# A change to a kernel

A Trainium2 kernel in Tile for eight cores. Each change is traced through the code before it is run; then its result is given, and at the end why.

## The inputs

From the reference program:

~~~python
D_MODEL = 2048
BATCH = 1
SEQ = 256
DEPTH = 1
N_BRANCH = 4
BRANCH_W = D_MODEL // 4
FOX_HEADS = 8
FOX_HD = BRANCH_W // FOX_HEADS
Q_BLOCK = 128
CONV_W = BRANCH_W
CONV_K = 31
GLA_HEADS = 4
GLA_DK = BRANCH_W // 2
GLA_DV = BRANCH_W
GLA_HK = GLA_DK // GLA_HEADS
GLA_HV = GLA_DV // GLA_HEADS
GLA_RANK = 16
GLA_TEMP = 16.0
GLA_CHUNK = 16
POOL_GROUPS = 4
POOL_GW = BRANCH_W // POOL_GROUPS
POOL_WINDOWS = (2, 4, 8, 16)
D_FF = 5632
FFN_K = 3
EPS = 1e-6
IN_SIZES = (BRANCH_W, BRANCH_W, BRANCH_W, FOX_HEADS,
            2 * CONV_W,
            GLA_DK, GLA_DK, GLA_DV, GLA_RANK, GLA_DV,
            BRANCH_W,
            N_BRANCH * D_MODEL)
D_IN = sum(IN_SIZES)
kernel_name = "hybrid_fox_conformer_gla_pool_block"
_first_inputs = setup_float32
_narrow_inputs = setup_float32
~~~

The reference program's inputs, by name, type and shape, before any split over the cores:

~~~text
x: bfloat16 [1, 256, 2048]
norm1_g: bfloat16 [1, 2048]
w_in: bfloat16 [1, 2048, 12824]
fox_fb: bfloat16 [1, 8]
fox_qg: bfloat16 [1, 64]
fox_kg: bfloat16 [1, 64]
conv_dw: bfloat16 [1, 31, 512]
conv_db: bfloat16 [1, 512]
conv_ln_g: bfloat16 [1, 512]
conv_ln_b: bfloat16 [1, 512]
gla_wa: bfloat16 [1, 16, 256]
gla_ba: bfloat16 [1, 256]
gla_og: bfloat16 [1, 512]
pool_w: bfloat16 [1, 4, 128, 128]
pool_scale: bfloat16 [1, 512]
gate_b: bfloat16 [1, 8192]
w_branch: bfloat16 [1, 4, 512, 2048]
w_out: bfloat16 [1, 2048, 2048]
norm2_g: bfloat16 [1, 2048]
ffn_up: bfloat16 [1, 2048, 11264]
ffn_dw: bfloat16 [1, 3, 11264]
ffn_db: bfloat16 [1, 11264]
ffn_down: bfloat16 [1, 5632, 2048]
~~~

## The kernel

This version passes the check below.

~~~python
import numpy as np
import ml_dtypes
import concourse.bass as bass
from concourse import mybir
ALL = ("core_a", "core_b", "hbm")
PAIR = ("core_a", "core_b")
ACTF = mybir.ActivationFunctionType
ALU = mybir.AluOpType
AX = mybir.AxisListType
BF = mybir.dt.bfloat16
F32 = mybir.dt.float32
EPS = 1e-6
R8 = [list(range(8))]
def input_shard_spec():
    return {
        "fox_fb": (None, ALL),
        "conv_dw": (None, None, ALL),
        "conv_db": (None, ALL),
        "gla_wa": (None, None, PAIR),
        "gla_ba": (None, PAIR),
        "gla_og": (None, ALL),
        "w_branch": (None, None, None, ALL),
        "w_out": (None, None, ALL),
        "norm2_g": (None, ALL),
        "ffn_down": (None, None, ALL),
    }
def _consts():
    bf = ml_dtypes.bfloat16
    i = np.arange(128)
    ident = np.eye(128)
    ident2 = (i[:, None] % 64 == np.arange(64)[None, :]).astype(np.float64)
    blk = (i[:, None] // 64 == i[None, :] // 64).astype(np.float64)
    cmask = np.where(i[None, :] <= i[:, None], 0.0, -1e30)
    masks = np.zeros((128, 8, 128))
    for lv in range(1, 8):
        b = 2**lv
        h = b // 2
        masks[:, lv - 1, :] = (
            (i[:, None] // b == i[None, :] // b) & (i[:, None] % b < h) & (i[None, :] % b >= h)
        )
    masks[:, 7, :] = np.eye(128)
    c = np.concatenate([ident, blk, cmask, ident2, masks.reshape(128, 1024)], axis=1).astype(bf)
    pm = np.zeros((4, 128, 3, 128))
    for g, w in enumerate((2, 4, 8, 16)):
        m = np.zeros((256, 256))
        for t in range(256):
            lo = max(t + 1 - w, 0)
            m[lo : t + 1, t] = 1.0 / (t + 1 - lo)
            m[t, t] -= 1.0
        pm[g, :, 0] = m[:128, :128]
        pm[g, :, 1] = m[:128, 128:]
        pm[g, :, 2] = m[128:, 128:]
    return c, pm.reshape(4, 128, 384).astype(bf)
def kernel(tc, ins, outs):
    nc = tc.nc
    V, A, P, T = nc.vector, nc.scalar, nc.gpsimd, nc.tensor
    cst, pmat = _consts()
    cst_d = nc.inline_tensor(cst, name="cst_tab")
    pm_d = nc.inline_tensor(pmat, name="pool_tab")
    win = ins["w_in"]
    x = ins["x"]
    out = outs[0]
    sp = nc.sync.partition_id()
    gp = nc.gpsimd.partition_id()
    with (
        tc.sbuf_pool(name="keep", bufs=1) as kp,
        tc.sbuf_pool(name="ring", bufs=8) as ring,
        tc.sbuf_pool(name="work", bufs=2) as wk,
        tc.psum_pool(name="pmm", bufs=4) as pmm,
        tc.psum_pool(name="psm", bufs=4) as psm,
    ):
        def mm(shape=(128, 512), dt=F32):
            return pmm.tile(list(shape), dt, tag="mm", name="mmt")
        def sm(shape=(128, 512), dt=F32):
            return psm.tile(list(shape), dt, tag="sm", name="smt")
        def chunk(cols=256):
            return ring.tile([128, 16, cols], BF, tag="w", name="wchunk")
        def keep(shape, dt, name, tag=None):
            return kp.tile(list(shape), dt, name=name, tag=tag or name)
        def wt(shape, dt, name, bufs=6):
            kb = int(np.prod(shape[1:])) * (4 if dt == F32 else 2)
            kb = max(64, kb)
            return wk.tile(list(shape), dt, name=name, tag=f"w{kb}", bufs=bufs)
        cs = keep([128, 1472], BF, "cs")
        ident, blk, cmask, ident2 = cs[:, 0:128], cs[:, 128:256], cs[:, 256:384], cs[:, 384:448]
        masks = cs[:, 448:1472]
        xt = keep([128, 2, 2048], BF, "xt", "t8")
        for h in range(2):
            nc.sync.dma_start(out=xt[:, h, :], in_=x[0, h * 128 : (h + 1) * 128, :])
        A.dma_start(out=cs[:, 0:448], in_=cst_d[:, 0:448])
        rowsA = keep([16, 128], BF, "rowsA")
        A.dma_start(out=rowsA[:], in_=ins["norm1_g"][0].rearrange("(k c) -> k c", c=128))
        epsc = keep([128, 1], F32, "epsc")
        V.memset(epsc[:], EPS)
        A.preload_act_table_set("natural_log_exp_and_others")
        ones_bf = keep([128, 128], BF, "ones_bf")
        V.memset(ones_bf[:], 1.0)
        lnones = keep([128, 128], BF, "lnones")
        V.memset(lnones[:], 1.0 / 512.0)
        ones_f = keep([128, 256], F32, "ones_f")
        V.memset(ones_f[:], 1.0)
        u2 = keep([128, 288], BF, "u2")
        V.memset(u2[:, 0:32], 0.0)
        V.memset(u2[:, 284:288], 0.0)
        inflight = []
        pace = [5.5]
        def wdma(dst, src, cost):
            d = nc.sync.dma_start(out=dst, in_=src)
            tot, dep = cost, None
            for prev, pc in reversed(inflight):
                tot += pc
                if tot > pace[0]:
                    dep = prev
                    break
            if dep is not None:
                tc.add_manual_dep(
                    d.ins, dep.ins.name,
                    mybir.DependencyInfo(mybir.DependencyClass.Sync, mybir.DependencyReason.DATA),
                    reason="pace weight loads",
                )
            inflight.append((d, cost))
        def kpc(src):
            return src.rearrange("(k p) c -> p k c", p=128)
        def wcols(dst, c0, n):
            wdma(dst, kpc(win[0, :, bass.ds(c0, n)]), max(0.9, n * (0.0228 if n < 256 else 0.0123)))
        def whalves(dst, src, n):
            for kh in range(2):
                wdma(dst[:, kh * 8 : kh * 8 + 8, :], kpc(src(kh * 1024)), n * 0.00615)
        C1 = chunk()
        pr = sp // 2
        wcols(C1[:, :, 192:208], 3592, 16)
        wcols(C1[:, :, 224:225], sp + 1536, 1)
        wcols(C1[:, :, 128:192], sp * 64 + 3608, 64)
        wcols(C1[:, :, 0:64], pr * 64 + 2568, 64)
        wcols(C1[:, :, 64:128], pr * 64 + 2824, 64)
        V.memset(C1[:, :, 208:224], 0.0)
        C0 = chunk()
        C2 = keep([128, 16, 256], BF, "C2", "t12")
        wcols(C0[:, :, 192:256], sp * 64 + 2056, 64)
        wcols(C0[:, :, 128:192], sp * 64 + 1544, 64)
        wcols(C2[:, :, 0:64], sp * 64 + 3080, 64)
        wcols(C2[:, :, 64:128], pr * 256 - sp * 64 + 3144, 64)
        wcols(C0[:, :, 0:64], sp * 64, 64)
        wcols(C0[:, :, 64:128], sp * 64 + 512, 64)
        wdma(cs[:, 448:1472], cst_d[:, 448:1472], 0.8)
        wcols(C2[:, :, 128:192], sp * 64 + 1024, 64)
        wcols(C2[:, :, 192:256], sp * 64 + 4120, 64)
        Wg = [chunk() for _ in range(4)]
        for n in range(4):
            whalves(Wg[n], lambda k, n=n: win[0, k : k + 1024, bass.ds(sp * 256 + (4632 + n * 2048), 256)], 256)
        wb = chunk()
        wbv = ins["w_branch"][0].rearrange("n (k p) c -> p (n k) c", p=128)
        for kh in range(2):
            wdma(wb[:, kh * 8 : kh * 8 + 8, :], wbv[:, kh * 8 : kh * 8 + 8, :], 1.57)
        wo = chunk()
        whalves(wo, lambda k: ins["w_out"][0, k : k + 1024, :], 256)
        up = ins["ffn_up"]
        pace[0] = 5.0
        WU = []
        for s in range(2):
            w = chunk()
            whalves(w, lambda k, s=s: up[0, k : k + 1024, bass.ds(sp * 704 + s * 5632, 256)], 256)
            WU.append(w)
        for kh in range(2):
            for s in range(2):
                w = ring.tile([128, 8, 384], BF, tag="w", name="wchunk")
                wdma(w[:], kpc(up[0, kh * 1024 : kh * 1024 + 1024, bass.ds(sp * 704 + (256 + s * 5632), 384)]), 2.36)
                WU.append(w)
        wl = keep([128, 16, 128], BF, "wl", "t12")
        for s in range(2):
            wdma(wl[:, :, s * 64 : s * 64 + 64], kpc(up[0, :, bass.ds(sp * 704 + (640 + s * 5632), 64)]), 1.46)
        dnw = ins["ffn_down"][0].rearrange("(r k) c -> k r c", r=8)
        WD = []
        for c in range(3):
            w = chunk()
            for s in range(2):
                i = c * 2 + s
                n = 128 if i < 5 else 64
                wdma(w[0:n, s * 8 : s * 8 + 8, :], dnw[i * 128 : i * 128 + n], 1.6)
            WD.append(w)
        rowsB = keep([32, 128], BF, "rowsB")
        V.memset(rowsB[:], 0.0)
        rowsC = keep([8, 16, 128], BF, "rowsC", "t4c")
        P.memset(rowsC[:], 0.0)
        wa2 = keep([16, 128], BF, "wa2")
        P.dma_start(out=wa2[:, 0:64], in_=ins["gla_wa"][0])
        P.dma_start(out=wa2[:, 64:128], in_=ins["gla_wa"][0])
        P.dma_start(out=rowsB[20:21, 0:64], in_=ins["gla_ba"][:, :])
        P.dma_start(out=rowsB[20:21, 64:128], in_=ins["gla_ba"][:, :])
        P.dma_start(out=rowsB[0:15, :], in_=ins["conv_dw"][0, 0:30, :].rearrange("(j two) c -> j (two c)", two=2))
        P.dma_start(out=rowsB[15:16, 0:64], in_=ins["conv_dw"][0, 30:31, :])
        P.dma_start(out=rowsB[16:17, 0:64], in_=ins["conv_db"][:, :])
        P.dma_start(out=rowsB[17:18, 0:64], in_=ins["gla_og"][:, :])
        P.dma_start(out=rowsC[0:4, 15, :], in_=ins["pool_scale"][0].rearrange("(k c) -> k c", c=128))
        A.dma_start(out=rowsB[19:20, 0:64], in_=ins["fox_qg"][:, :])
        A.dma_start(out=rowsB[19:20, 64:128], in_=ins["fox_kg"][:, :])
        A.dma_start(out=rowsB[21:22, 96:97], in_=ins["fox_fb"][:, :])
        pw = keep([128, 4, 128], BF, "pw")
        P.dma_start(out=pw[:], in_=ins["pool_w"][0].rearrange("g p c -> p g c"))
        pm = keep([128, 3, 128], BF, "pm")
        P.dma_start(
            out=pm[:], in_=pm_d[bass.ds(gp // 2, 1), :, :].rearrange("o p (b c) -> (o p) b c", b=3)
        )
        xown = keep([128, 2, 256], BF, "xown")
        P.dma_start(out=xown[:], in_=x[0, :, bass.ds(gp * 256, 256)].rearrange("(h p) c -> p h c", p=128))
        P.dma_start(
            out=rowsC[0:2, 8:12, :],
            in_=ins["gate_b"][0].rearrange("(n d) -> n d", n=4)[:, bass.ds(gp * 256, 256)].rearrange(
                "n (k c) -> k n c", c=128
            ),
        )
        P.dma_start(out=rowsC[0:4, 12, :], in_=ins["conv_ln_g"][0].rearrange("(k c) -> k c", c=128))
        P.dma_start(out=rowsC[0:4, 13, :], in_=ins["conv_ln_b"][0].rearrange("(k c) -> k c", c=128))
        P.dma_start(out=rowsC[0:2, 14, :], in_=ins["norm2_g"][0].rearrange("(k c) -> k c", c=128))
        for s in range(2):
            P.dma_start(
                out=rowsC[0:5, 3 * s : 3 * s + 3, :],
                in_=ins["ffn_dw"][0, :, bass.ds(gp * 704 + s * 5632, 640)].rearrange("k (i c) -> i k c", c=128),
            )
            P.dma_start(
                out=rowsC[5:6, 0:3, s * 64 : s * 64 + 64],
                in_=ins["ffn_dw"][0:1, :, bass.ds(gp * 704 + (640 + s * 5632), 64)],
            )
            P.dma_start(
                out=rowsC[0:5, 6 + s, :],
                in_=ins["ffn_db"][0, bass.ds(gp * 704 + s * 5632, 640)].rearrange("(k c) -> k c", c=128),
            )
            P.dma_start(
                out=rowsC[5:6, 6, s * 64 : s * 64 + 64], in_=ins["ffn_db"][0:1, bass.ds(gp * 704 + (640 + s * 5632), 64)]
            )
        G = {}
        for nm in ("conv", "fox", "pool", "gla"):
            G[nm] = keep([128, 8, 256], BF, "G" + nm)
        Gy = [keep([128, 8, 256], BF, f"Gy{h}") for h in range(2)]
        Gx = [keep([128, 8, 258], BF, f"Gx{h}") for h in range(2)]
        Gg = [[keep([128, 8, 256], BF, f"Gg{i}") for i in range(3)], [G["conv"], G["fox"], G["pool"]]]
        Gf = Gy
        shared = [G[nm][:] for nm in G] + [g[:] for g in Gy + Gx + Gg[0]]
        with (
            tc.collective(replica_groups=R8, shared_outs=shared, sems=16) as cc,
            tc.manual_schedule(engines={mybir.EngineType.PE, mybir.EngineType.Activation, mybir.EngineType.DVE}),
        ):
            nsem = [0]
            def gather(dst, src):
                s = cc.sems[nsem[0]]
                nsem[0] += 1
                inc = cc.remote_dma_broadcast_einops(dst, src, remote_sem=s, repeat="R p f -> S p R f")
                cc.wait_inc(s, 16, acquire=[dst])
            wps = sm((128, 128))
            def warm(n):
                for _ in range(n):
                    T.matmul(wps[:], lhsT=ones_bf[:], rhs=ones_bf[:], start=True, stop=True)
            warm(44)
            ss1 = keep([128, 4], F32, "ss1")
            rs1 = keep([128, 2], F32, "rs1")
            g1 = keep([128, 16], F32, "g1")
            xn = [keep([128, 2048], BF, "junk", "t4a"), keep([128, 2048], BF, "junk2", "t4b")]
            groups = [(0, 4, V), (4, 7, A), (7, 10, V), (10, 13, A), (13, 16, V)]
            tps = {}
            for n, (k0, k1, eng) in enumerate(groups):
                t = (mm if n < 4 else sm)((128, 4, 256), BF)
                for kt in range(k0, k1):
                    tps[kt] = (t[:, kt - k0, :], eng)
            for h in range(2):
                j = xn[h]
                A.activation(out=j[:, 0:1024], in_=xt[:, h, 0:1024], func=ACTF.Square, accum_out=ss1[:, 2 * h : 2 * h + 1])
                V.scalar_tensor_tensor(
                    out=j[:, 1024:2048], in0=xt[:, h, 1024:2048], scalar=1.0, in1=xt[:, h, 1024:2048],
                    op0=ALU.mult, op1=ALU.mult, accum_out=ss1[:, 2 * h + 1 : 2 * h + 2],
                )
                V.tensor_tensor(
                    out=rs1[:, h : h + 1], in0=ss1[:, 2 * h : 2 * h + 1], in1=ss1[:, 2 * h + 1 : 2 * h + 2], op=ALU.add
                )
                A.activation(out=rs1[:, h : h + 1], in_=rs1[:, h : h + 1], func=ACTF.Ln, scale=1.0 / 2048, bias=epsc[:])
                A.activation(out=rs1[:, h : h + 1], in_=rs1[:, h : h + 1], func=ACTF.Exp, scale=-0.5)
                if h == 0:
                    tgA = sm((128, 16), BF)
                    T.transpose(tgA[:, 0:16], rowsA[:], ident[0:16, 0:16])
                    V.tensor_copy(g1[:], tgA[:, 0:16])
                for q in range(2):
                    V.tensor_scalar(
                        out=j[:, q * 1024 : q * 1024 + 1024], in0=xt[:, h, q * 1024 : q * 1024 + 1024],
                        scalar1=rs1[:, h : h + 1], scalar2=None, op0=ALU.mult,
                    )
                for kt in range(16):
                    T.transpose(
                        tps[kt][0][:, h * 128 : (h + 1) * 128], xn[h][:, kt * 128 : (kt + 1) * 128], ident
                    )
                if h == 0:
                    warm(30)
            hT = keep([128, 16, 256], BF, "hT")
            for kt in range(16):
                src, eng = tps[kt]
                if eng is V:
                    V.tensor_scalar(out=hT[:, kt, :], in0=src, scalar1=g1[:, kt : kt + 1], scalar2=None, op0=ALU.mult)
                else:
                    A.activation(out=hT[:, kt, :], in_=src, func=ACTF.Copy, scale=g1[:, kt : kt + 1])
            def proj(dst, w, c0, n):
                for kt in range(16):
                    T.matmul(dst, lhsT=w[:, kt, c0 : c0 + n], rhs=hT[:, kt, :], start=kt == 0, stop=kt == 15)
            prm = keep([128, 32], F32, "prm")
            prb = keep([128, 16], BF, "prb")
            prc = keep([128, 16, 8], F32, "prc")
            def col(i, a=0, b=128):
                return prm[a:b, i : i + 1]
            def colc(s, i, a=0, b=128):
                return prc[a:b, s, i : i + 1]
            z4 = mm((128, 256))
            proj(z4[0:97, :], C1, 128, 97)
            gaT = wt([16, 256], BF, "gaT")
            A.activation(out=gaT[:], in_=z4[64:80, :], func=ACTF.Copy)
            tgB = sm((128, 32), BF)
            T.transpose(tgB[:, 0:32], rowsB[:], ident[0:32, 0:32])
            V.tensor_copy(prm[:], tgB[:, 0:32])
            V.tensor_copy(prb[:], tgB[:, 0:16])
            xg = sm((128, 256))
            T.matmul(xg[:], lhsT=wa2[:], rhs=gaT[:], start=True, stop=True)
            z2 = mm((128, 256))
            proj(z2[:], C1, 0, 128)
            dwd = keep([128, 16, 64], BF, "dwd")
            P.tensor_tensor(
                out=dwd[:],
                in0=ident2.unsqueeze(1).broadcast_to([128, 16, 64]),
                in1=prb[:].unsqueeze(2).broadcast_to([128, 16, 64]),
                op=ALU.mult,
            )
            def logsig(dst, src, bias, m):
                A.activation(out=dst, in_=src, func=ACTF.Abs, bias=bias)
                A.activation(out=dst, in_=dst, func=ACTF.Exp, scale=-1.0)
                A.activation(out=dst, in_=dst, func=ACTF.Ln, bias=1.0)
                if bias is None or isinstance(bias, float):
                    V.tensor_scalar(out=m, in0=src, scalar1=0.0, scalar2=None, op0=ALU.min)
                else:
                    V.tensor_scalar(out=m, in0=src, scalar1=bias, scalar2=0.0, op0=ALU.add, op1=ALU.min)
                V.tensor_tensor(out=dst, in0=m, in1=dst, op=ALU.subtract)
            gx = wt([128, 256], F32, "gx")
            gmin = wt([128, 256], F32, "gmin")
            logsig(gx[:], xg[:], col(20), gmin[:])
            Bc = keep([128, 256], F32, "Bc")
            V.tensor_tensor_scan(Bc[:], ones_f[:], gx[:], 0.0, op0=ALU.mult, op1=ALU.add)
            qq = keep([128, 256], BF, "qq")
            kk = keep([128, 256], BF, "kk")
            for hf in range(2):
                A.activation(out=qq[hf * 64 : hf * 64 + 64, :], in_=z2[0:64, :], func=ACTF.Copy, scale=0.125)
                A.activation(out=kk[hf * 64 : hf * 64 + 64, :], in_=z2[64:128, :], func=ACTF.Copy)
            Dl = keep([128, 4, 256], F32, "Dl", "t4a")
            for lv in range(8, 0, -1):
                hf, j = (lv - 1) // 4, (lv - 1) % 4
                b = 2**lv
                h = b // 2
                ps = slice(hf * 64, hf * 64 + 64)
                v3 = Bc[ps, :].rearrange("p (n b) -> p n b", b=b)
                d3 = Dl[ps, j, :].rearrange("p (n b) -> p n b", b=b)
                rf = v3[:, :, h - 1 : h].broadcast_to([64, 256 // b, h])
                V.tensor_tensor(out=d3[:, :, 0:h], in0=rf, in1=v3[:, :, 0:h], op=ALU.subtract)
                V.tensor_tensor(out=d3[:, :, h:b], in0=v3[:, :, h:b], in1=rf, op=ALU.subtract)
            z1 = mm((128, 256))
            proj(z1[:], C0, 128, 128)
            ce = wt([64, 256], F32, "ce")
            cmin = wt([64, 256], F32, "cmin")
            logsig(ce[:], z1[64:128, :], 0.0, cmin[:])
            A.activation(out=ce[:], in_=ce[:], func=ACTF.Exp)
            V.tensor_tensor(out=u2[0:64, 30:286], in0=z1[0:64, :], in1=ce[:], op=ALU.mult)
            V.tensor_copy(u2[64:128, 29:285], u2[0:64, 30:286])
            vt = [keep([128, 256], BF, f"vt{h}") for h in range(2)]
            def vproj(c0, c1):
                for h in range(2):
                    zt = mm((128, 128))
                    for kt in range(16):
                        T.matmul(
                            zt[:, 0 : c1 - c0], lhsT=hT[:, kt, h * 128 : (h + 1) * 128], rhs=C2[:, kt, c0:c1],
                            start=kt == 0, stop=kt == 15,
                        )
                    A.activation(out=vt[h][:, c0:c1], in_=zt[:, 0 : c1 - c0], func=ACTF.Copy)
            vproj(0, 128)
            E3 = keep([128, 3, 4, 256], BF, "E3", "t8")
            Ee, QE, KE = E3[:, 0], E3[:, 1], E3[:, 2]
            A.activation(out=Ee, in_=Dl[:], func=ACTF.Exp, scale=1.0 / 16)
            V.tensor_tensor(out=QE, in0=Ee, in1=qq[:].unsqueeze(1).broadcast_to([128, 4, 256]), op=ALU.mult)
            V.tensor_tensor(out=KE, in0=Ee, in1=kk[:].unsqueeze(1).broadcast_to([128, 4, 256]), op=ALU.mult)
            lz = keep([97, 256], F32, "lz")
            zmin = wt([128, 256], F32, "zmin")
            logsig(lz[:], z4[0:97, :], col(21, 0, 97), zmin[0:97, :])
            cv = sm((64, 256))
            for j in range(16):
                T.matmul(cv[:], lhsT=dwd[:, j, :], rhs=u2[:, 2 * j : 2 * j + 256], start=j == 0, stop=j == 15)
            mconv = keep([64, 256], BF, "mconv")
            A.activation(out=mconv[:], in_=cv[:], func=ACTF.Identity, bias=col(16, 0, 64))
            gather(G["conv"][0:64], mconv[:])
            ats = []
            for tb in range(2):
                tsl = slice(tb * 128, tb * 128 + 128)
                at = wt([128, 8, 128], BF, "at", bufs=2)
                for hf in range(2):
                    ap_ = sm((128, 4, 128))
                    ps = slice(hf * 64, hf * 64 + 64)
                    for j in range(4):
                        if hf == 1 and j == 3:
                            T.matmul(ap_[:, j, :], lhsT=kk[ps, tsl], rhs=qq[ps, tsl], start=True, stop=True)
                        else:
                            T.matmul(ap_[:, j, :], lhsT=KE[ps, j, tsl], rhs=QE[ps, j, tsl], start=True, stop=True)
                    V.tensor_tensor(
                        out=at[:, hf * 4 : hf * 4 + 4, :],
                        in0=ap_[:],
                        in1=masks[:, hf * 512 : hf * 512 + 512].rearrange("p (l t) -> p l t", l=4),
                        op=ALU.mult,
                    )
                ats.append(at)
            ax = sm((128, 128))
            T.matmul(ax[:], lhsT=KE[64:128, 3, 0:128], rhs=QE[64:128, 3, 128:256], start=True, stop=True)
            atx = wt([128, 128], BF, "atx")
            A.activation(out=atx[:], in_=ax[:], func=ACTF.Copy)
            z0 = mm((128, 256))
            proj(z0[:], C0, 0, 128)
            sq0 = wt([128, 256], BF, "sq0")
            A.activation(out=sq0[:], in_=z0[:], func=ACTF.Square)
            sr = keep([64, 256], F32, "sr")
            A.activation(out=sr[:], in_=lz[0:64, :], func=ACTF.Exp)
            V.tensor_tensor(out=sr[:], in0=z4[0:64, :], in1=sr[:], op=ALU.mult)
            nfc = keep([1, 256], F32, "nfc")
            V.tensor_tensor_scan(nfc[:], ones_f[0:1, :], lz[96:97, :], 0.0, op0=ALU.mult, op1=ALU.subtract)
            sps = sm((128, 256))
            T.matmul(sps[:], lhsT=blk, rhs=sq0[:], start=True, stop=True)
            frs = wt([128, 256], F32, "frs")
            A.activation(out=frs[:], in_=sps[:], func=ACTF.Ln, scale=1.0 / 64, bias=epsc[:])
            A.activation(out=frs[:], in_=frs[:], func=ACTF.Exp, scale=-0.5)
            qg8 = keep([64, 1], F32, "qg8")
            V.tensor_scalar(out=qg8[:], in0=col(19, 0, 64), scalar1=0.125, scalar2=None, op0=ALU.mult)
            qn = keep([64, 256], BF, "qn")
            kn = keep([64, 256], BF, "kn")
            V.scalar_tensor_tensor(out=qn[:], in0=z0[0:64, :], scalar=qg8[:], in1=frs[0:64, :], op0=ALU.mult, op1=ALU.mult)
            V.scalar_tensor_tensor(
                out=kn[:], in0=z0[64:128, :], scalar=col(19, 64, 128), in1=frs[64:128, :], op0=ALU.mult, op1=ALU.mult
            )
            oT = sm((128, 256))
            for tb in range(2):
                tsl = slice(tb * 128, tb * 128 + 128)
                for lv in range(8):
                    T.matmul(
                        oT[:, tsl], lhsT=vt[tb][:, 0:128], rhs=ats[tb][:, lv, :], start=lv == 0,
                        stop=(lv == 7 and tb == 0),
                    )
            T.matmul(oT[:, 128:256], lhsT=vt[0][:, 0:128], rhs=atx[:], start=False, stop=True)
            sqo = wt([128, 256], BF, "sqo")
            A.activation(out=sqo[:], in_=oT[:], func=ACTF.Square)
            vproj(128, 256)
            sso = sm((64, 256))
            T.matmul(sso[:], lhsT=ones_bf[:, 0:64], rhs=sqo[:], start=True, stop=True)
            gr = wt([64, 256], F32, "gr")
            A.activation(out=gr[:], in_=sso[:], func=ACTF.Ln, scale=1.0 / 128, bias=epsc[0:64])
            A.activation(out=gr[:], in_=gr[:], func=ACTF.Exp, scale=-0.5)
            V.tensor_tensor(out=gr[:], in0=gr[:], in1=sr[:], op=ALU.mult)
            mgla = keep([64, 256], BF, "mgla")
            V.scalar_tensor_tensor(
                out=mgla[:], in0=oT[0:64, :], scalar=col(17, 0, 64), in1=gr[:], op0=ALU.mult, op1=ALU.mult
            )
            gather(G["gla"][0:64], mgla[:])
            pts = []
            for tb in range(2):
                n = (tb + 1) * 128
                sc = sm((128, 256))
                T.matmul(sc[:, :n], lhsT=qn[:, tb * 128 : (tb + 1) * 128], rhs=kn[:, :n], start=True, stop=False)
                T.matmul(sc[:, :n], lhsT=ones_f[0:1, 0:128], rhs=nfc[0:1, :n], start=False, stop=False)
                T.matmul(sc[:, tb * 128 : n], lhsT=ident, rhs=cmask, start=False, stop=True)
                nmx = wt([128, 1], F32, "nmx")
                V.tensor_reduce(out=nmx[:], in_=sc[:, :n], axis=AX.X, op=ALU.max, negate=True)
                pr_t = wt([128, 256], BF, "pr_t")
                sume = wt([128, 1], F32, "sume")
                A.activation(out=pr_t[:, :n], in_=sc[:, :n], func=ACTF.Exp, bias=nmx[:], accum_out=sume[:])
                pts.append((pr_t, sume))
            for tb in range(2):
                n = (tb + 1) * 128
                pr_t, sume = pts[tb]
                V.reciprocal(sume[:], sume[:])
                V.tensor_scalar(out=pr_t[:, :n], in0=pr_t[:, :n], scalar1=sume[:], scalar2=None, op0=ALU.mult)
            mx = sm((64, 256))
            T.matmul(mx[:, 0:128], lhsT=vt[0][:, 192:256], rhs=pm[:, 0, :], start=True, stop=True)
            T.matmul(mx[:, 128:256], lhsT=vt[0][:, 192:256], rhs=pm[:, 1, :], start=True, stop=False)
            T.matmul(mx[:, 128:256], lhsT=vt[1][:, 192:256], rhs=pm[:, 2, :], start=False, stop=True)
            mpool = keep([64, 256], BF, "mpool")
            A.activation(out=mpool[:], in_=mx[:], func=ACTF.Copy)
            gather(G["pool"][0:64], mpool[:])
            gs = keep([128, 2, 8, 128], BF, "gs", "t4b")
            tgC = sm((128, 16, 8), BF)
            for s in range(16):
                T.transpose(tgC[:, s, :], rowsC[:, s, :], ident[0:8, 0:8])
            V.tensor_copy(prc[:], tgC[:])
            hb = keep([128, 4, 8], F32, "hb")
            V.tensor_scalar(out=hb[:], in0=prc[:, 8:12, :], scalar1=0.5, scalar2=None, op0=ALU.mult)
            g2h = keep([128, 8], F32, "g2h")
            V.tensor_scalar(out=g2h[:], in0=prc[:, 14, :], scalar1=0.5, scalar2=None, op0=ALU.mult)
            ident_2 = keep([128, 128], BF, "ident_2")
            V.tensor_scalar(out=ident_2[:], in0=ident, scalar1=2.0, scalar2=None, op0=ALU.mult)
            def gate(h, n):
                zg = mm((128, 2, 128))
                for m in range(2):
                    for kt in range(16):
                        T.matmul(
                            zg[:, m, :], lhsT=Wg[n][:, kt, m * 128 : m * 128 + 128], rhs=hT[:, kt, h * 128 : h * 128 + 128],
                            start=kt == 0, stop=kt == 15,
                        )
                return zg
            def tanh(h, n, zg):
                for m in range(2):
                    A.activation(
                        out=gs[:, h, 2 * n + m, :], in_=zg[:, m, :], func=ACTF.Tanh, scale=0.5, bias=hb[:, n, m : m + 1]
                    )
            def pairup(nm):
                g4 = G[nm][:].rearrange("p (g two) t -> p g two t", two=2)
                V.tensor_copy(g4[64:128, :, 0, :], g4[0:64, :, 1, :])
                return g4[:, :, 0, :]
            cg = pairup("conv")
            osq = keep([128, 2, 4, 256], BF, "osq", "t4c")
            sqc, ob = osq[:, 0], osq[:, 1]
            A.activation(out=sqc, in_=cg, func=ACTF.Square)
            mup = sm((128, 256))
            ex2 = sm((128, 256))
            for g in range(4):
                T.matmul(mup[:], lhsT=lnones[:], rhs=cg[:, g, :], start=g == 0, stop=g == 3)
            for g in range(4):
                T.matmul(ex2[:], lhsT=lnones[:], rhs=sqc[:, g, :], start=g == 0, stop=g == 3)
            zg0 = gate(0, 0)
            pTs = []
            for tb in range(2):
                n = (tb + 1) * 128
                ptp = sm((128, 256), BF)
                for s in range(tb + 1):
                    T.transpose(ptp[:, s * 128 : (s + 1) * 128], pts[tb][0][:, s * 128 : (s + 1) * 128], ident)
                pT = wt([128, 256], BF, "pT")
                V.tensor_copy(pT[:, :n], ptp[:, :n])
                pTs.append(pT)
            mu = wt([128, 256], F32, "mu")
            V.tensor_copy(mu[:], mup[:])
            cvv = wt([128, 256], F32, "cvv")
            V.tensor_tensor(out=cvv[:], in0=mu[:], in1=mu[:], op=ALU.mult)
            V.tensor_tensor(out=cvv[:], in0=ex2[:], in1=cvv[:], op=ALU.subtract)
            V.tensor_scalar(out=cvv[:], in0=cvv[:], scalar1=0.0, scalar2=None, op0=ALU.max)
            A.activation(out=cvv[:], in_=cvv[:], func=ACTF.Ln, bias=epsc[:])
            A.activation(out=cvv[:], in_=cvv[:], func=ACTF.Exp, scale=-0.5)
            fo = sm((64, 256))
            for tb in range(2):
                for s in range(tb + 1):
                    T.matmul(
                        fo[:, tb * 128 : tb * 128 + 128], lhsT=vt[s][:, 128:192], rhs=pTs[tb][:, s * 128 : (s + 1) * 128],
                        start=s == 0, stop=s == tb,
                    )
            mfox = keep([64, 256], BF, "mfox")
            V.tensor_copy(mfox[:], fo[:])
            gather(G["fox"][0:64], mfox[:])
            A.preload_act_table_set("silu_and_others")
            ct = keep([128, 4, 256], F32, "ct", "t4a")
            V.tensor_tensor(out=ct[:], in0=cg, in1=mu[:].unsqueeze(1).broadcast_to([128, 4, 256]), op=ALU.subtract)
            V.tensor_tensor(out=ct[:], in0=ct[:], in1=cvv[:].unsqueeze(1).broadcast_to([128, 4, 256]), op=ALU.mult)
            for g in range(4):
                A.activation(out=ob[:, g, :], in_=ct[:, g, :], func=ACTF.Silu, scale=colc(12, g), bias=colc(13, g))
            zg1 = gate(0, 1)
            tanh(0, 0, zg0)
            pg = pairup("pool")
            op = keep([128, 4, 256], BF, "op")
            for g2 in range(2):
                po = sm((128, 2, 256))
                for g in range(2):
                    T.matmul(po[:, g, :], lhsT=pw[:, g2 * 2 + g, :], rhs=pg[:, g2 * 2 + g, :], start=True, stop=True)
                for g in range(2):
                    V.tensor_scalar(
                        out=op[:, g2 * 2 + g, :], in0=po[:, g, :], scalar1=colc(15, g2 * 2 + g), scalar2=None, op0=ALU.mult
                    )
            tanh(0, 1, zg1)
            tanh(0, 2, gate(0, 2))
            srcs = [(1, ob), (2, pairup("gla")), (0, pairup("fox")), (3, op)]
            tanh(0, 3, gate(0, 3))
            def branch(h):
                ya = wt([128, 2, 128], F32, "ya")
                my = keep([128, 2, 128], BF, f"my{h}")
                for k, (n, o) in enumerate(srcs):
                    br = mm((128, 2, 128))
                    for m in range(2):
                        for g in range(4):
                            T.matmul(
                                br[:, m, :], lhsT=wb[:, n * 4 + g, m * 128 : m * 128 + 128],
                                rhs=o[:, g, h * 128 : h * 128 + 128], start=g == 0, stop=g == 3,
                            )
                    sg = gs[:, h, 2 * n : 2 * n + 2, :]
                    if k == 0:
                        V.scalar_tensor_tensor(out=ya[:], in0=sg, scalar=1.0, in1=br[:], op0=ALU.add, op1=ALU.mult)
                    else:
                        t = wt([128, 2, 128], F32, "brt")
                        V.scalar_tensor_tensor(out=t[:], in0=sg, scalar=1.0, in1=br[:], op0=ALU.add, op1=ALU.mult)
                        dst = my[:] if k == 3 else ya[:]
                        V.tensor_tensor(out=dst, in0=ya[:], in1=t[:], op=ALU.add)
                gather(Gy[h][:], my[:].rearrange("p m t -> p (m t)"))
            x1f = keep([128, 2, 2, 128], F32, "x1f")
            rb = keep([128, 2, 128], F32, "rb")
            identf = keep([128, 128], F32, "identf")
            V.tensor_copy(identf[:], ident)
            def wout(h):
                mxg = keep([128, 258], BF, f"mxg{h}")
                x1 = mm((128, 2, 128))
                for m in range(2):
                    T.matmul(
                        x1[:, m, :], lhsT=xown[:, h, m * 128 : m * 128 + 128], rhs=ident_2[:], start=True, stop=False,
                    )
                    for kt in range(16):
                        T.matmul(
                            x1[:, m, :], lhsT=wo[:, kt, m * 128 : m * 128 + 128],
                            rhs=Gy[h][:, kt // 2, (kt % 2) * 128 : (kt % 2) * 128 + 128], start=False, stop=kt == 15,
                        )
                sqx = wt([128, 2, 128], BF, "sqx")
                A.activation(out=sqx[:], in_=x1[:], func=ACTF.Square, scale=0.5)
                for m in range(2):
                    V.tensor_scalar(
                        out=mxg[:, m * 128 : m * 128 + 128], in0=x1[:, m, :], scalar1=g2h[:, m : m + 1], scalar2=None, op0=ALU.mult
                    )
                sx = sm((128, 2))
                for m in range(2):
                    T.matmul(sx[:, 0:1], lhsT=sqx[:, m, :], rhs=ones_bf[:, 0:1], start=m == 0, stop=m == 1)
                V.tensor_copy(mxg[:, 256:257], sx[:, 0:1])
                V.tensor_tensor(out=mxg[:, 257:258], in0=sx[:, 0:1], in1=mxg[:, 256:257], op=ALU.subtract)
                gather(Gx[h][:], mxg[:])
                A.activation(out=x1f[:, h], in_=x1[:], func=ACTF.Copy, scale=0.5)
            def rstd2(h, dg):
                ss2 = wt([128, 1], F32, "ss2")
                y = wt([128, 1], F32, "yn")
                t = wt([128, 1], F32, "tn")
                I32 = mybir.dt.int32
                V.tensor_reduce(out=ss2[:], in_=Gx[h][:, :, 256:258], axis=AX.XY, op=ALU.add)
                yield
                V.tensor_scalar(out=ss2[:], in0=ss2[:], scalar1=1.0 / 2048, scalar2=EPS, op0=ALU.mult, op1=ALU.add)
                yield
                V.tensor_scalar(
                    out=y[:].bitcast(I32), in0=ss2[:].bitcast(I32), scalar1=1, scalar2=None, op0=ALU.logical_shift_right
                )
                yield
                V.tensor_scalar(
                    out=y[:].bitcast(I32), in0=y[:].bitcast(I32), scalar1=-1, scalar2=0x5F3759DF, op0=ALU.mult, op1=ALU.add
                )
                yield
                for _ in range(3):
                    V.tensor_tensor(out=t[:], in0=y[:], in1=y[:], op=ALU.mult)
                    yield
                    V.scalar_tensor_tensor(out=t[:], in0=t[:], scalar=-0.5, in1=ss2[:], op0=ALU.mult, op1=ALU.mult)
                    yield
                    V.scalar_tensor_tensor(out=y[:], in0=t[:], scalar=1.5, in1=y[:], op0=ALU.add, op1=ALU.mult)
                    yield
                V.tensor_scalar(out=dg, in0=identf[:], scalar1=y[:], scalar2=None, op0=ALU.mult)
            side = []
            def pump(n=1):
                while side and n:
                    n -= 1
                    if next(side[0], 1) == 1:
                        side.pop()
            def rstd2b(h, dg):
                rbp = sm((128, 128))
                T.matmul(rbp[:], lhsT=ones_f[:, 0:128], rhs=dg[:], start=True, stop=True)
                V.tensor_copy(rb[:, h, :], rbp[:])
            ua = keep([128, 11, 258], BF, "ua", "t8")
            V.memset(ua[:, :, 0:2], 0.0)
            gi = [[keep([128, 2, 128], BF, f"gi{h}{c}") for c in range(3)] for h in range(2)]
            for h in range(2):
                V.memset(gi[h][2][64:128, 1, :], 0.0)
            def upw(i, s, kt):
                if i < 2:
                    return WU[s][:, kt, i * 128 : i * 128 + 128]
                if i < 5:
                    return WU[2 + (kt // 8) * 2 + s][:, kt % 8, i * 128 - 256 : i * 128 - 128]
                return wl[:, kt, :]
            def up_mm(h, i):
                ns = 2 if i < 5 else 1
                p = mm((128, 2, 128))
                for s in range(ns):
                    for kt in range(16):
                        T.matmul(
                            p[:, s, :], lhsT=upw(i, s, kt), rhs=Gx[h][:, kt // 2, (kt % 2) * 128 : (kt % 2) * 128 + 128],
                            start=kt == 0, stop=kt == 15,
                        )
                return p
            def up_a(h, i, p):
                ns = 2 if i < 5 else 1
                t0 = h * 128
                V.tensor_tensor(
                    out=ua[:, 2 * i : 2 * i + ns, 2 + t0 : 130 + t0], in0=p[:, 0:ns, :],
                    in1=rb[:, h, :].unsqueeze(1).broadcast_to([128, ns, 128]), op=ALU.mult,
                )
                cav = wt([128, 2, 128], F32, "cav")
                tav = wt([128, 2, 128], F32, "tav")
                if i < 5:
                    parts = [(0, 128, 2 * i, 0, cav[:, 0, :], tav[:, 0, :]), (0, 128, 2 * i + 1, 3, cav[:, 1, :], tav[:, 1, :])]
                else:
                    parts = [
                        (0, 64, 2 * i, 0, cav[0:64, 0, :], tav[0:64, 0, :]),
                        (64, 128, 2 * i, 0, cav[0:64, 1, :], tav[64:128, 0, :]),
                    ]
                for a, b, slot, s0, dst, t in parts:
                    A.activation(
                        out=t, in_=ua[a:b, slot, 2 + t0 : 130 + t0], func=ACTF.Identity, scale=colc(s0 + 2, i, a, b),
                        bias=colc(6 + s0 // 3, i, a, b),
                    )
                return parts, cav
            def up_b(h, i, st):
                parts, cav = st
                t0 = h * 128
                for a, b, slot, s0, dst, t in parts:
                    pump()
                    V.scalar_tensor_tensor(
                        out=t, in0=ua[a:b, slot, 1 + t0 : 129 + t0], scalar=colc(s0 + 1, i, a, b), in1=t,
                        op0=ALU.mult, op1=ALU.add,
                    )
                for a, b, slot, s0, dst, t in parts:
                    pump()
                    V.scalar_tensor_tensor(
                        out=dst, in0=ua[a:b, slot, t0 : 128 + t0], scalar=colc(s0, i, a, b), in1=t, op0=ALU.mult, op1=ALU.add
                    )
            def up_s(h, i, st):
                n = 128 if i < 5 else 64
                cav = st[1]
                sa = wt([128, 128], F32, "sa")
                A.activation(out=sa[0:n, :], in_=cav[0:n, 0, :], func=ACTF.Silu)
                return sa, cav
            def up_c(h, i, sa, cav):
                n = 128 if i < 5 else 64
                V.tensor_tensor(out=gi[h][i // 2][0:n, i % 2, :], in0=sa[0:n, :], in1=cav[0:n, 1, :], op=ALU.mult)
                if i % 2:
                    gather(Gg[h][i // 2][:], gi[h][i // 2][:].rearrange("p m t -> p (m t)"))
            pend = []
            def up_step(h, i, p):
                st = up_a(h, i, p) if p is not None else None
                if pend:
                    ph, pi, pst = pend.pop()
                    up_b(ph, pi, pst)
                    sa, cav = up_s(ph, pi, pst)
                    pump(2)
                    up_c(ph, pi, sa, cav)
                if st:
                    pend.append((h, i, st))
            def down(h):
                dn = mm((128, 256))
                for m in range(2):
                    T.matmul(
                        dn[:, m * 128 : m * 128 + 128], lhsT=x1f[:, h, m, :], rhs=identf[:], start=m == 0, stop=False,
                        skip_group_check=True,
                    )
                for i in range(6):
                    n = 128 if i < 5 else 64
                    w = WD[i // 2]
                    for r in range(8):
                        T.matmul(
                            dn[:], lhsT=Gg[h][i // 2][0:n, r, (i % 2) * 128 : (i % 2) * 128 + 128],
                            rhs=w[0:n, (i % 2) * 8 + r, :], start=False, stop=(i == 5 and r == 7), skip_group_check=True,
                        )
                fin = keep([128, 256], BF, f"fin{h}")
                V.tensor_copy(fin[:], dn[:])
                gather(Gf[h][:], fin[:])
                nc.sync.dma_start(
                    out=out[0, h * 128 : h * 128 + 128, :].rearrange("p (r c) -> p r c", r=8), in_=Gf[h][:]
                )
            branch(0)
            for n in range(3):
                tanh(1, n, gate(1, n))
            wout(0)
            tanh(1, 3, gate(1, 3))
            branch(1)
            dgs = [wt([128, 128], F32, "dg") for _ in range(2)]
            side.append(rstd2(0, dgs[0][:]))
            pump(99)
            p0 = up_mm(0, 0)
            p1 = up_mm(0, 1)
            rstd2b(0, dgs[0])
            up_step(0, 0, p0)
            up_step(0, 1, p1)
            wout(1)
            for i in range(2, 4):
                up_step(0, i, up_mm(0, i))
            up_step(0, 4, up_mm(0, 4))
            p5 = up_mm(0, 5)
            side.append(rstd2(1, dgs[1][:]))
            up_step(0, 5, p5)
            p0 = up_mm(1, 0)
            pump(99)
            rstd2b(1, dgs[1])
            up_step(1, 0, p0)
            for i in range(1, 6):
                up_step(1, i, up_mm(1, i))
            up_step(1, 6, None)
            down(0)
            down(1)
~~~

## The check

Each version is built for the chip and then run in the instruction-level simulator with its race detector on. The run must end, and the outputs must be finite and agree with the reference within bounds. A version can fail by a data race, a semaphore race, a deadlock, NaN or inf, wrong values, a read of memory that it has not written, or a refusal by the build. The simulator fills memory that was never written with NaN and refuses most reads of bytes that still belong to an earlier tile. Tile gives a tile its slot at its first write; tiles of one tag take their slots in the order in which the code first writes them, while other ready work may be reordered; a deadlock over slots is found when the kernel is built.

## Change 1, to the kernel above

~~~diff
--- before.py
+++ after.py
@@ -87,7 +87,7 @@
         xt = keep([128, 2, 2048], BF, "xt", "t8")
         for h in range(2):
             nc.sync.dma_start(out=xt[:, h, :], in_=x[0, h * 128 : (h + 1) * 128, :])
-        A.dma_start(out=cs[:, 0:448], in_=cst_d[:, 0:448])
+        nc.sync.dma_start(out=cs[:, 0:448], in_=cst_d[:, 0:448])
         rowsA = keep([16, 128], BF, "rowsA")
         A.dma_start(out=rowsA[:], in_=ins["norm1_g"][0].rearrange("(k c) -> k c", c=128))
         epsc = keep([128, 1], F32, "epsc")
@@ -175,8 +175,14 @@
             w = chunk()
             for s in range(2):
                 i = c * 2 + s
-                n = 128 if i < 5 else 64
-                wdma(w[0:n, s * 8 : s * 8 + 8, :], dnw[i * 128 : i * 128 + n], 1.6)
+                if i < 5:
+                    wdma(w[:, s * 8 : s * 8 + 8, :], dnw[i * 128 : i * 128 + 128], 1.6)
+                else:
+                    for two in range(2):
+                        wdma(
+                            w[two * 64 : two * 64 + 64, 8:12, :],
+                            dnw[640:704].rearrange("k (g two) c -> two k g c", two=2)[two], 0.4,
+                        )
             WD.append(w)
         rowsB = keep([32, 128], BF, "rowsB")
         V.memset(rowsB[:], 0.0)
@@ -263,9 +269,10 @@
                     tps[kt] = (t[:, kt - k0, :], eng)
             for h in range(2):
                 j = xn[h]
-                A.activation(out=j[:, 0:1024], in_=xt[:, h, 0:1024], func=ACTF.Square, accum_out=ss1[:, 2 * h : 2 * h + 1])
+                q = 1024 + 384 * h
+                A.activation(out=j[:, 0:q], in_=xt[:, h, 0:q], func=ACTF.Square, accum_out=ss1[:, 2 * h : 2 * h + 1])
                 V.scalar_tensor_tensor(
-                    out=j[:, 1024:2048], in0=xt[:, h, 1024:2048], scalar=1.0, in1=xt[:, h, 1024:2048],
+                    out=j[:, q:2048], in0=xt[:, h, q:2048], scalar=1.0, in1=xt[:, h, q:2048],
                     op0=ALU.mult, op1=ALU.mult, accum_out=ss1[:, 2 * h + 1 : 2 * h + 2],
                 )
                 V.tensor_tensor(
@@ -372,6 +379,24 @@
                             start=kt == 0, stop=kt == 15,
                         )
                     A.activation(out=vt[h][:, c0:c1], in_=zt[:, 0 : c1 - c0], func=ACTF.Copy)
+            def gate(h, n):
+                zg = mm((128, 2, 128))
+                for m in range(2):
+                    for kt in range(16):
+                        T.matmul(
+                            zg[:, m, :], lhsT=Wg[n][:, kt, m * 128 : m * 128 + 128], rhs=hT[:, kt, h * 128 : h * 128 + 128],
+                            start=kt == 0, stop=kt == 15,
+                        )
+                return zg
+            def tanh(h, n, zg):
+                for m in range(2):
+                    A.activation(
+                        out=gs[:, h, 2 * n + m, :], in_=zg[:, m, :], func=ACTF.Tanh, scale=0.5, bias=hb[:, n, m : m + 1]
+                    )
+            def pairup(nm):
+                g4 = G[nm][:].rearrange("p (g two) t -> p g two t", two=2)
+                V.tensor_copy(g4[64:128, :, 0, :], g4[0:64, :, 1, :])
+                return g4[:, :, 0, :]
             vproj(0, 128)
             E3 = keep([128, 3, 4, 256], BF, "E3", "t8")
             Ee, QE, KE = E3[:, 0], E3[:, 1], E3[:, 2]
@@ -444,6 +469,10 @@
             sqo = wt([128, 256], BF, "sqo")
             A.activation(out=sqo[:], in_=oT[:], func=ACTF.Square)
             vproj(128, 256)
+            cg = pairup("conv")
+            osq = keep([128, 2, 4, 256], BF, "osq", "t4c")
+            sqc, ob = osq[:, 0], osq[:, 1]
+            A.activation(out=sqc, in_=cg, func=ACTF.Square)
             sso = sm((64, 256))
             T.matmul(sso[:], lhsT=ones_bf[:, 0:64], rhs=sqo[:], start=True, stop=True)
             gr = wt([64, 256], F32, "gr")
@@ -480,6 +509,12 @@
             mpool = keep([64, 256], BF, "mpool")
             A.activation(out=mpool[:], in_=mx[:], func=ACTF.Copy)
             gather(G["pool"][0:64], mpool[:])
+            mup = sm((128, 256))
+            ex2 = sm((128, 256))
+            for g in range(4):
+                T.matmul(mup[:], lhsT=lnones[:], rhs=cg[:, g, :], start=g == 0, stop=g == 3)
+            for g in range(4):
+                T.matmul(ex2[:], lhsT=lnones[:], rhs=sqc[:, g, :], start=g == 0, stop=g == 3)
             gs = keep([128, 2, 8, 128], BF, "gs", "t4b")
             tgC = sm((128, 16, 8), BF)
             for s in range(16):
@@ -491,34 +526,6 @@
             V.tensor_scalar(out=g2h[:], in0=prc[:, 14, :], scalar1=0.5, scalar2=None, op0=ALU.mult)
             ident_2 = keep([128, 128], BF, "ident_2")
             V.tensor_scalar(out=ident_2[:], in0=ident, scalar1=2.0, scalar2=None, op0=ALU.mult)
-            def gate(h, n):
-                zg = mm((128, 2, 128))
-                for m in range(2):
-                    for kt in range(16):
-                        T.matmul(
-                            zg[:, m, :], lhsT=Wg[n][:, kt, m * 128 : m * 128 + 128], rhs=hT[:, kt, h * 128 : h * 128 + 128],
-                            start=kt == 0, stop=kt == 15,
-                        )
-                return zg
-            def tanh(h, n, zg):
-                for m in range(2):
-                    A.activation(
-                        out=gs[:, h, 2 * n + m, :], in_=zg[:, m, :], func=ACTF.Tanh, scale=0.5, bias=hb[:, n, m : m + 1]
-                    )
-            def pairup(nm):
-                g4 = G[nm][:].rearrange("p (g two) t -> p g two t", two=2)
-                V.tensor_copy(g4[64:128, :, 0, :], g4[0:64, :, 1, :])
-                return g4[:, :, 0, :]
-            cg = pairup("conv")
-            osq = keep([128, 2, 4, 256], BF, "osq", "t4c")
-            sqc, ob = osq[:, 0], osq[:, 1]
-            A.activation(out=sqc, in_=cg, func=ACTF.Square)
-            mup = sm((128, 256))
-            ex2 = sm((128, 256))
-            for g in range(4):
-                T.matmul(mup[:], lhsT=lnones[:], rhs=cg[:, g, :], start=g == 0, stop=g == 3)
-            for g in range(4):
-                T.matmul(ex2[:], lhsT=lnones[:], rhs=sqc[:, g, :], start=g == 0, stop=g == 3)
             zg0 = gate(0, 0)
             pTs = []
             for tb in range(2):
@@ -537,6 +544,7 @@
             V.tensor_scalar(out=cvv[:], in0=cvv[:], scalar1=0.0, scalar2=None, op0=ALU.max)
             A.activation(out=cvv[:], in_=cvv[:], func=ACTF.Ln, bias=epsc[:])
             A.activation(out=cvv[:], in_=cvv[:], func=ACTF.Exp, scale=-0.5)
+            A.preload_act_table_set("silu_and_others")
             fo = sm((64, 256))
             for tb in range(2):
                 for s in range(tb + 1):
@@ -547,15 +555,8 @@
             mfox = keep([64, 256], BF, "mfox")
             V.tensor_copy(mfox[:], fo[:])
             gather(G["fox"][0:64], mfox[:])
-            A.preload_act_table_set("silu_and_others")
-            ct = keep([128, 4, 256], F32, "ct", "t4a")
-            V.tensor_tensor(out=ct[:], in0=cg, in1=mu[:].unsqueeze(1).broadcast_to([128, 4, 256]), op=ALU.subtract)
-            V.tensor_tensor(out=ct[:], in0=ct[:], in1=cvv[:].unsqueeze(1).broadcast_to([128, 4, 256]), op=ALU.mult)
-            for g in range(4):
-                A.activation(out=ob[:, g, :], in_=ct[:, g, :], func=ACTF.Silu, scale=colc(12, g), bias=colc(13, g))
+            pg = pairup("pool")
             zg1 = gate(0, 1)
-            tanh(0, 0, zg0)
-            pg = pairup("pool")
             op = keep([128, 4, 256], BF, "op")
             for g2 in range(2):
                 po = sm((128, 2, 256))
@@ -565,8 +566,14 @@
                     V.tensor_scalar(
                         out=op[:, g2 * 2 + g, :], in0=po[:, g, :], scalar1=colc(15, g2 * 2 + g), scalar2=None, op0=ALU.mult
                     )
-            tanh(0, 1, zg1)
-            tanh(0, 2, gate(0, 2))
+            ct = keep([128, 4, 256], F32, "ct", "t4a")
+            V.tensor_tensor(out=ct[:], in0=cg, in1=mu[:].unsqueeze(1).broadcast_to([128, 4, 256]), op=ALU.subtract)
+            V.tensor_tensor(out=ct[:], in0=ct[:], in1=cvv[:].unsqueeze(1).broadcast_to([128, 4, 256]), op=ALU.mult)
+            for g in range(4):
+                A.activation(out=ob[:, g, :], in_=ct[:, g, :], func=ACTF.Silu, scale=colc(12, g), bias=colc(13, g))
+            zg2 = gate(0, 2)
+            for n, z in enumerate((zg0, zg1, zg2)):
+                tanh(0, n, z)
             srcs = [(1, ob), (2, pairup("gla")), (0, pairup("fox")), (3, op)]
             tanh(0, 3, gate(0, 3))
             def branch(h):
@@ -739,13 +746,15 @@
                         dn[:, m * 128 : m * 128 + 128], lhsT=x1f[:, h, m, :], rhs=identf[:], start=m == 0, stop=False,
                         skip_group_check=True,
                     )
+                g2 = Gg[h][2][:].rearrange("p (g two) t -> p g two t", two=2)
+                V.tensor_copy(g2[64:128, :, 0, 128:256], g2[0:64, :, 1, 128:256])
                 for i in range(6):
-                    n = 128 if i < 5 else 64
                     w = WD[i // 2]
-                    for r in range(8):
+                    for r in range(8 if i < 5 else 4):
+                        slot = r if i < 5 else 2 * r
                         T.matmul(
-                            dn[:], lhsT=Gg[h][i // 2][0:n, r, (i % 2) * 128 : (i % 2) * 128 + 128],
-                            rhs=w[0:n, (i % 2) * 8 + r, :], start=False, stop=(i == 5 and r == 7), skip_group_check=True,
+                            dn[:], lhsT=Gg[h][i // 2][:, slot, (i % 2) * 128 : (i % 2) * 128 + 128],
+                            rhs=w[:, (i % 2) * 8 + r, :], start=False, stop=(i == 5 and r == 3), skip_group_check=True,
                         )
                 fin = keep([128, 256], BF, f"fin{h}")
                 V.tensor_copy(fin[:], dn[:])
@@ -770,10 +779,10 @@
             wout(1)
             for i in range(2, 4):
                 up_step(0, i, up_mm(0, i))
-            up_step(0, 4, up_mm(0, 4))
-            p5 = up_mm(0, 5)
+            p4 = up_mm(0, 4)
             side.append(rstd2(1, dgs[1][:]))
-            up_step(0, 5, p5)
+            up_step(0, 4, p4)
+            up_step(0, 5, up_mm(0, 5))
             p0 = up_mm(1, 0)
             pump(99)
             rstd2b(1, dgs[1])
~~~

### Trace

1. The hunks in order, with what each touches.
   - The `cs[:, 0:448]` load moves from the ACT queue to the SP queue.
   - The sixth down-weight block is loaded as two 64-partition halves into `w[...,8:12,:]`.
   - The Square split point becomes `q = 1024 + 384 * h`.
   - `gate`, `tanh` and `pairup` are defined earlier.
   - `cg`, `osq` (tag `t4c`) and the Square into `sqc` move to just after `vproj(128, 256)`.
   - The `mup` and `ex2` matmuls (psum tag `sm`) move ahead of `gs` and `tgC`.
   - The `silu_and_others` preload moves ahead of `fo`.
   - `ct` (tag `t4a`), the Silu loop, `pg` and the tanh calls are reordered, with `zg2` held (psum tag `mm`).
   - `down` copies odd-rank halves within `Gg[h][2]` and runs four matmuls for i=5.
   - `side.append(rstd2(1, ...))` moves before `up_step(0, 4, p4)`.

2. The `cs` load. The SP queue issues the two `xt` loads, then `cs`, then weights. The destination is the same tile, and Tile orders its readers (`ident` in `tgA`) by dependency. An SP load is a plain copy, which HWDGE may issue. Nothing is lost.

3. Down weights. `dnw` has shape [704, 8, 256]. `dnw[640:704].rearrange("k (g two) c -> two k g c", two=2)[two]` is [64, 4, 256], holding rank 2g+two. Destination `w[two * 64 : two * 64 + 64, 8:12, :]` is also [64, 4, 256]. For two=0, g=0 it is rank 0 at partitions 0-63, slot 8; for two=1, g=3 it is rank 7 at 64-127, slot 11. Slots 12-15 are unwritten; whether they are read is left to step 8.

4. Square split. At h=0, q=1024: ACT covers 0:1024 and DVE 1024:2048. At h=1, q=1408: 0:1408 and 1408:2048. The two accumulators land in columns 2h and 2h+1 and their sum still covers 2048 elements. The later `for q in range(2)` rebinds `q`, but the next h trip assigns it again before use. Sound.

5. Moved functions. `tanh` names `gs` and `hb`, both bound later in `kernel`. The first call is `tanh(0, n, z)` in the new loop, after `gs = keep(...)` and `hb = keep(...)`. `pairup` uses only `G` and `V`. The early `pairup("conv")` waits on the conv gather, which every core starts before, at `gather(G["conv"][0:64], mconv[:])`; the peers do not need anything from later code to send it. No cross-core cycle there.

6. The early `osq`. Does its slot exist at that point? `osq = keep([128, 2, 4, 256], BF, "osq", "t4c")` is 2·4·256·2 = 4096 bytes per partition under tag `t4c`. The pool is `tc.sbuf_pool(name="keep", bufs=1)`, so the tag has one slot. Its other tile is `rowsC = keep([8, 16, 128], BF, "rowsC", "t4c")`, first written by `P.memset(rowsC[:], 0.0)` long before. So `osq` can take the slot only after the last access of `rowsC`.
   - The last accesses are `T.transpose(tgC[:, s, :], rowsC[:, s, :], ident[0:8, 0:8])` for s = 0, a middle s = 8, and s = 15. No other line reads `rowsC`.
   - In the old order these sixteen transposes stood before `osq` and its Square, so the slot was freed first.
   - In the new order `A.activation(out=sqc, in_=cg, func=ACTF.Square)` is the first write of `osq`, and it stands before `sso`. The transposes remain after `gs = keep(...)`, several dozen lines later.

7. Could the transposes run early anyway? `tc.manual_schedule` names PE, Activation and DVE, so those engines keep the written order. On PE the order after the change is `sso`, the `sc` matmuls, `mx`, the four `mup` matmuls, the four `ex2` matmuls, then the `tgC` transposes.
   - `ex2` has `rhs=sqc[:, g, :]`, so it needs the Square's result.
   - The Square needs the `t4c` slot, hence the release of `rowsC`.
   - That release needs transpose s=15, which stands behind `ex2` on PE.
   The chain closes: Square → release of `rowsC` → `tgC` transposes → `ex2` → Square.
   - A second loop closes even sooner: ACT is held at the Square, so the `gr` Ln behind it on ACT cannot run; `mgla` and later the Exp into `pr_t` and the copy into `mpool` do not run either.
   - Nothing about data arrival can open it. The cycle involves only slot release, program order and the read of `sqc` by `ex2`, identical on all eight cores, so it is present on every schedule. Slots are assigned while the kernel is built, so the cycle is met there.

8. Remaining places, briefly. In `down`, the new copy writes `Gg[h][2]` partitions 64:128, even ranks, columns 128:256, from partitions 0:64 of odd ranks. It comes after the gather's `acquire=[dst]`, and the form matches the operands of `pairup`: one input, 32-aligned starts, SBUF to SBUF on VectorE. For i=5, r=0..3 reads slots 0, 2, 4, 6 against weight slots 8..11, which pairs rank 2r in the lower half with rank 2r+1 in the upper half. Slots 12-15 of the weight tile are not read, which closes step 3. The stop flag falls at r=3, the last trip.

9. Other tags. Psum `sm` sees `mx`, `mup`, `ex2`, `tgC`: four tiles for four bufs. `ptp` for tb=0 follows once `mx` has been copied to `mpool`; for tb=1 once `tgC` has been copied to `prc`. That alone would flow. Psum `mm` holds `zg0`, `zg1`, `zg2` as three of four before the tanh loop frees them. `ct` under `t4a` follows `Dl`, whose last reader is the Exp into `Ee`. `rstd2(1, ...)` needs `Gx[1]`, gathered in `wout(1)` before it. None of these adds a failure.

10. Weighing. The arithmetic of the packed down projection is right and no unordered access was found. The one fault is the `t4c` slot: `osq` is first written before the last read of `rowsC`, and that read is queued on PE behind a matmul that needs `osq`. It is certain on every schedule and would be met at build, before any value could be wrong. The forecast is a deadlock over slots.

Verdict before the run: it deadlocks (chance of passing: 3 in 100).

### Result

The version deadlocked.

~~~text
concourse.bass_interp.DeadlockException: Deadlock detected!
Tile smt_729 (needed by I-730, InstMatmult from kernel.py::506) is waiting for a slot of tag 'sm' of pool 'psm' (bufs=4); all of that tag's slots are held by smt_638, smt_697, smt_707, smt_716.
Tile osq_695 (needed by I-696, InstActivation from kernel.py::475) is waiting for a slot of tag 't4c' of pool 'keep' (bufs=1); all of that tag's slots are held by rowsC_197.
Tile wchunk_174 (needed by I-175, InstDMACopy from kernel.py::108) is waiting for a slot of tag 'w' of pool 'ring' (bufs=8); all of that tag's slots are held by wchunk_150, wchunk_151, wchunk_152, wchunk_153, wchunk_162, wchunk_165, wchunk_168, wchunk_171.
If the tiles on a line above must be live at the same time, raise bufs= for their tag or give some of them another tag.
Core 0, ins I-177, InstDMACopy from kernel.py::108 deadlocked waiting for instruction I-175, InstDMACopy from kernel.py::108 to start in instruction I-177
Core 0, ins I-179, InstDMACopy from kernel.py::108 deadlocked waiting for instruction I-175, InstDMACopy from kernel.py::108 to complete in instruction I-179
Core 0, ins I-186, InstDMACopy from kernel.py::108 deadlocked waiting for instruction I-181, InstDMACopy from concourse/kernel
~~~

## Trying a fix

Steps 6 and 7 found it: osq_695 (I-696, line 475) waits for rowsC_197 in t4c (bufs=1); smt_729 is `mx`, blocked behind it. The sixteen `tgC` transposes must precede the Square on PE. Moving them with the `prc` copy keeps the early Square and adds no space.

~~~diff
--- before.py
+++ after.py
@@ -470,4 +470,8 @@
             A.activation(out=sqo[:], in_=oT[:], func=ACTF.Square)
             vproj(128, 256)
+            tgC = sm((128, 16, 8), BF)
+            for s in range(16):
+                T.transpose(tgC[:, s, :], rowsC[:, s, :], ident[0:8, 0:8])
+            V.tensor_copy(prc[:], tgC[:])
             cg = pairup("conv")
             osq = keep([128, 2, 4, 256], BF, "osq", "t4c")
@@ -517,8 +521,4 @@
                 T.matmul(ex2[:], lhsT=lnones[:], rhs=sqc[:, g, :], start=g == 0, stop=g == 3)
             gs = keep([128, 2, 8, 128], BF, "gs", "t4b")
-            tgC = sm((128, 16, 8), BF)
-            for s in range(16):
-                T.transpose(tgC[:, s, :], rowsC[:, s, :], ident[0:8, 0:8])
-            V.tensor_copy(prc[:], tgC[:])
             hb = keep([128, 4, 8], F32, "hb")
             V.tensor_scalar(out=hb[:], in0=prc[:, 8:12, :], scalar1=0.5, scalar2=None, op0=ALU.mult)
~~~

The last read of `rowsC` now precedes the Square and `ex2`, so `t4c` is released without either. In `sm`, `oT`, `tgC`, `sso` and the first `sc` fill four slots; the `prc` copy frees one before the second `sc`. Later, `mup`, `ex2` and both `ptp` tiles fit in four. `hb` still follows `prc`. The remaining risk is a race or wrong value in the packed down projection that the deadlock hid; recounting its slots found none. Chance of passing: 90 in 100.

The patched version passed the check.

The patch cures the fault: the run passed, though the patched version was not run on a chip. "must precede the Square on PE" is too strict: the Square runs on ACT, and the transposes need only stand on PE where they can run while ACT is held at the Square, with an `sm` slot left for `tgC`. Calling smt_729 `mx` rests on code order. The early Square stays; `pairup("conv")` on DVE and `sso` on PE now follow the `prc` copy and the transposes. Ahead of `oT` would likely also do.

## Why change 1 failed

A tile can take the one slot of its tag only after the last access of the tile before it, and no engine's written order may put that access behind work that waits for the new tile. The rule comes from `bufs=1` and `tc.manual_schedule`. In the original kernel the transposes stood before `osq`.

The link that the trace leaves open is tag `sm`. With ACT held at the Square, the `gr` Ln and both `pr_t` Exps behind it cannot run. So `sso` and both `sc` tiles stay live, and `oT` too, since `mgla` needs `gr`. These likely fill the four slots when `mx` asks for one, and the transposes stand behind `mx` on PE. The waiting weight load is likely a consequence. The build stops while ordering instructions, so no program exists.

The trace in hindsight. The forecast was right; steps 6 and 7 decided it. Step 7's first chain, through `ex2`, is real in the written order, but PE stops earlier, likely at `mx`. Its "second loop closes even sooner" names the stalled ACT work without the link that closes it: the four `sm` slots. Step 9 counts "`mx`, `mup`, `ex2`, `tgC`" and leaves out `oT`, `sso` and the two `sc` tiles that likely hold those slots at `mx`, so its "None of these adds a failure" misses the `sm` wait that the message lists. The packed down projection cleared in steps 3 and 8 stands in the patched version, which passed; no second fault showed.

To carry over. When a tile's first write moves earlier in a manually ordered section, check that the last access of the previous tile under its single-slot tag can still run without it: no engine's order may put that access behind work that needs the new tile, directly or through the slots of another tag.
